# Gated sliding-window attention and pooling block with Winograd-form matrix products

A Trainium2 kernel in Tile, and a series of changes to it. Each change is traced through the code, then its result is given.

The kernel multiplies 1024-wide matrices as two-by-two blocks with Winograd sums (`B11`, `T1` to `T4` and the rest), each operand split into a high and a low F32R part, and handles the 2048 tokens as two stages `s` of 1024. In `attention` a loop over steps `n` issues score, transpose and value matmuls, while the generator `filling` puts the block products of other projections between them. Work that belongs to a step is queued with `later` and issued by `run_coming` in the order of the step and of `len(coming)` at queueing; `take_p` and `take_wide` use it for the moving sums of the pooling branch. `Ordered` keeps the instructions issued through it in program order on each engine, Tile adds the semaphores, and a tile keeps its slot until its last reader. Raw blocks and their sums pass through DRAM stores such as `pin_d`, which `keep_raw` and `sums_to` fill and `set_steps` fetches.

## The inputs

The reference program's inputs, by name, type and shape:

~~~text
x: float32 [1, 2048, 1024]
c: float32 [1, 1024]
rel_bias: float32 [32, 16]
w_ada: float32 [1, 1024, 3072]
b_ada: float32 [1, 3072]
w_in: float32 [1, 1024, 6400]
sinks: float32 [1, 16]
w_pool_mix: float32 [1, 4, 256, 256]
pool_scale: float32 [1, 1024]
w_attn_proj: float32 [1, 1024, 1024]
w_pool_proj: float32 [1, 1024, 1024]
w_out: float32 [1, 1024, 1024]
ln_gain: float32 [1, 1024]
ln_bias: float32 [1, 1024]
~~~

## The kernel

This version passes the check below. Parts that the changes do not touch are left out, as marked.

~~~python
import math
from contextlib import ExitStack
from itertools import cycle
import numpy as np
import concourse.bass as bass
import concourse.tile as tile
from concourse import mybir
from concourse.masks import make_identity
from concourse._compat import with_exitstack
F32 = mybir.dt.float32
F32R = mybir.dt.float32r
AF = mybir.ActivationFunctionType
ALU = mybir.AluOpType
PSUM = bass.MemoryType.PSUM
DRAM = bass.MemoryType.DRAM
P = 128
D = 1024
S = 2048
KT = D // P
CH = 512
NCH = S // CH
NB = CH // P
HEADS = 16
HD = 64
WIN = 128
BUCKETS = 32
MAX_DIST = 128
BIG = 1.0e30
ALPHA = 2.0 ** 0.25
EPS = 1e-5
POOL_W = (2, 4, 8, 16)
ET = 256
WIDE = 64
TQ, TK, TV, TAG, TPG, TMA, TMP = 0, 8, 9, 10, 18, 26, 34
# ... lines 35 to 43 left out
    def __init__(self, tc, engine):
        self.tc, self.engine = tc, engine
    def __getattr__(self, name):
        op = getattr(self.engine, name)
        return lambda *args, **kw: self.tc.keep_in_program_order(op(*args, **kw))
# ... lines 49 to 71 left out
):
    nc = tc.nc
    pe, act, dve, pool, sp = (Ordered(tc, e) for e in (nc.tensor, nc.scalar, nc.vector, nc.gpsimd, nc.sync))
    dp = ctx.enter_context(tc.tile_pool(name="dp", bufs=1, space=DRAM))
    cp = ctx.enter_context(tc.tile_pool(name="cp", bufs=1))
    ps = ctx.enter_context(tc.tile_pool(name="ps", bufs=1, space=PSUM))
    wp = ctx.enter_context(tc.tile_pool(name="wp", bufs=1))
    def set_tile(pl, n):
        return pl.tile([P, 4, 2, CH], F32R, tag=f"set_{n}", name=f"set_{n}")
    sets = {n: set_tile(cp, n) for n in ("B11", "T1", "B21")}
    ident = cp.tile([P, P], F32, name="ident")
    mod = cp.tile([P, 24], F32, name="mod")
    nsink = cp.tile([P, HEADS], F32, name="nsink")
    psc = cp.tile([P, KT], F32, name="psc")
    carry = cp.tile([P, KT, 16], F32, name="carry")
    fix = cp.tile([P, 4, 16], F32, name="fix")
    mhalf = cp.tile([P, 1], F32, name="mhalf")
    warm = cp.tile([P, 1], F32, name="warm")
    own = cp.tile([P, 2, P], mybir.dt.int8, name="own")
    mask = cp.tile([P, P], F32, name="mask")
    wmix_d = dp.tile([KT, P, KT, P], F32, name="wmix_d")
    k_d = dp.tile([2, P, 2, P + 2 * CH], F32, name="k_d")
    v_d = dp.tile([2, P, 2 * NB, P], F32, name="v_d")
    k_end_d = dp.tile([P, 2, P], F32, name="k_end_d")
    v_end_d = dp.tile([P, P], F32, name="v_end_d")
    v_last_d = dp.tile([P, P], F32, name="v_last_d")
    dv_d = dp.tile([2, P, 2 * NB, P], F32, name="dv_d")
    e_d = dp.tile([HEADS, ET], F32, name="e_d")
    e_rep = dp.tile([P, HEADS, ET], F32, name="e_rep")
    gate_d = dp.tile([KT, P], F32, name="gate_d")
    set_names = ("B11", "T1", "T2", "B21", "T3", "B22", "T4", "B12")
    KEPT = ("T1", "T2", "T3", "B22")
    def set_store(name):
        return {n: dp.tile([2, P, 2, CH], F32, name=f"{name}_{n}") for n in set_names}
# ... lines 106 to 109 left out
    gates_d = {n: dp.tile([2, KT, 2, P, CH], F32, name=f"{n}_d") for n in ("ag", "pg", "ma", "mp")}
    wide_d = dp.tile([KT, 2, P, CH], F32, name="wide_d")
    y_d = dp.tile([2, KT, 2, P, CH], F32, name="y_d")
    def cols(t, n):
        return t[:, n * CH : (n + 1) * CH]
    def as32(ap):
        return ap.bitcast(F32)
    def low(engine, dst, src, hi):
        engine.tensor_tensor(dst, src, as32(hi), ALU.subtract)
    def mm(*args, **kw):
        pe.matmul(*args, **kw)
    def mm3(acc, whi, wlo, uhi, ulo, start, stop, **kw):
        mm(acc, whi, uhi, start=start, stop=False, **kw)
        mm(acc, whi, ulo, start=False, stop=False, **kw)
        mm(acc, wlo, uhi, start=False, stop=stop, **kw)
    stage_ps = []
    def bank(tag="mm"):
        if tag == "mm":
            return ps.tile([P, CH], F32, tag=tag, bufs=4, name=tag)
        pl, bufs = stage_ps[-1]
        return pl.tile([P, CH], F32, tag=tag, bufs=bufs[tag], name=tag)
    class Pools:
        def __init__(self, name, lg=2, pt=1, pv=1, **bufs):
            self.name, self.bufs, self.turns = name, bufs, {}
            self.banks = {"lg": lg, "pt": pt, "pv": pv}
        def __enter__(self):
            self.stack = ExitStack()
            self.t = self.stack.enter_context(tc.tile_pool(name=self.name, bufs=1, reuse_waits="tile"))
            banks = tc.tile_pool(name=f"{self.name}_ps", bufs=1, space=PSUM, reuse_waits="tile")
            stage_ps.append((self.stack.enter_context(banks), self.banks))
            return self
        def __exit__(self, *e):
            self.stack.close()
        def weights(self):
            return wp.tile([P, 4, CH], F32, tag="W", bufs=2, name="W")
        def last(self, own):
            return (self.t if own else wp).tile([P, CH], F32, tag="A22", bufs=2, name="A22")
        def split(self):
            return wp.tile([P, D], F32R, tag="wset", bufs=4, name="w_set")
        def turn_of(self, ring):
            return next(self.turns[ring]) if ring in self.turns else None
        def spare(self, dt=F32, ring="spare"):
# ... lines 152 to 154 left out
            return self.t.tile([P, D], dt, tag="spare", bufs=self.bufs["spare"], name="spare")
        def c(self, name="c", dt=F32, tag="c"):
            return self.t.tile([P, CH], dt, tag=tag, bufs=self.bufs[tag], name=name)
        def p(self, name):
            return self.c(name, tag="p")
# ... lines 160 to 168 left out
    def put(q, store, name, i, src):
        q.dma_start(store[name][i // 2, :, i % 2, :], src)
    def sums_to(ph, store, i, load, work=None, eng=pool):
        b = []
        def x(r, c):
            return b[r][:, c * CH : (c + 1) * CH]
        def fetch():
            b.extend((ph.spare(), ph.spare()))
            b.reverse()
            for r in (1, 0):
                load(b[r], r)
        def sub(out, a, c):
            return lambda: eng.tensor_tensor(x(*out), x(*a), x(*c), ALU.subtract)
        todo = [(0, fetch)]
        if work:
            todo += [(4, lambda: work(b[0], 0)), (5.5, lambda: work(b[1], 1))]
        made = [("B11", (0, 0)), ("B21", (1, 0)), ("B22", (1, 1))] if work else []
        puts = [(5 + 0.6 * n, *x) for n, x in enumerate(made)]
        at = 7.5 if work else 4
        for out, a, c, name in (
            ((0, 1), (0, 1), (0, 0), "T1"),
            ((1, 1), (1, 1), (0, 1), "T2"),
            ((1, 0), (1, 0), (1, 1), "T4"),
            ((0, 0), (1, 1), (0, 0), "T3"),
        ):
            todo.append((at, sub(out, a, c)))
            puts.append((at + 2.5, name, out))
            at += 1.5
        for at, name, z in puts:
            todo.append((at, lambda name=name, z=z: put(sp, store, name, i, x(*z))))
        return sorted(todo, key=lambda t: t[0])
    def load_raw(store, i):
        def load(x, r):
            for c in range(2):
                sp.dma_start(cols(x, c), store[(("B11", "B12"), ("B21", "B22"))[r][c]][i // 2, :, i % 2, :])
        return load
    class Quad:
        def __init__(self, srcs, consume, ahead=None):
            self.srcs, self.consume, self.ahead = srcs, consume, ahead
        def load(self, ph, own, q=nc.sync, e=nc.gpsimd):
            self.w, self.a22 = ph.weights(), ph.last(own)
            x = self.w
# ... lines 211 to 221 left out
        def load_raw(self, ph):
            self.w, self.a22 = ph.weights(), ph.last(False)
            sp.dma_start(self.a22, self.srcs[1][:, CH:])
            sp.dma_start(self.w[:, 0::3, :], by_two(self.srcs[0]))
        def sum1(self, e):
            e.tensor_tensor(self.w[:, 1, :], self.w[:, 2, :], self.a22, ALU.add)
# ... lines 228 to 231 left out
        def late(self, e=nc.gpsimd):
            x = self.w
            e.tensor_tensor(x[:, 3, :], x[:, 3, :], x[:, 1, :], ALU.subtract)
        def first(self):
            return self.w[:, 0:2]
        def second(self):
            return self.w[:, 1::2]
        def third(self):
            return self.w[:, 2:4]
        def block(self, name):
            if name == "T4":
                return self.a22
            return self.w[:, {"B11": 0, "T1": 1, "T2": 1, "B21": 3, "T3": 2, "B22": 3}[name], :]
    def halves(hi, lo):
        return [(hi[:, x * CH : (x + 1) * CH], lo[:, x * CH : (x + 1) * CH]) for x in range(2)]
    def by_two(t):
        return t.rearrange("p (a c) -> p a c", a=2)
    def pair_split(ph, raw, a=nc.scalar, d=nc.vector):
        hi, lo = ph.split(), ph.split()
        a.copy(by_two(hi), raw)
        low(d, by_two(lo), raw, by_two(hi))
        return halves(hi, lo)
    def half_split(ph, raw):
        s = ph.split()
        hi, lo = s[:, 0:CH], s[:, CH:]
        nc.scalar.copy(hi, raw)
        low(nc.vector, lo, raw, hi)
        return hi, lo
    def product(acc, w, name, first=False, i0=0, i1=4):
        t = sets[name]
        hi, lo = w
# ... lines 263 to 272 left out
    def front(ph, q, tick, w=None, then=None):
# ... lines 274 to 282 left out
        return a, b, None, None
    def back(ph, grp, opened, nxt, own, tick):
        st = []
        for q in grp:
# ... lines 287 to 317 left out
        def ask(q):
            defer(1, lambda: q.load(ph, own, nc.sync, None))
            defer(3, lambda: q.sum1(nc.gpsimd))
# ... lines 321 to 396 left out
    def defer(ticks, f):
        due.append((now[0] + ticks, len(due), f))
# ... lines 399 to 426 left out
    def steps(hooks, groups, start, todo):
        sizes = [5 * len(g) + 2 * len(n) for g, n in zip(groups, groups[1:] + [[]])]
        for offset, f in todo:
            gi, at = 0, int(start + offset)
            while at >= sizes[gi]:
                at -= sizes[gi]
                gi += 1
            hooks.setdefault((gi, at), []).append(f)
    PLAN = (
# ... lines 436 to 438 left out
    SPLIT_AT = (2, 3, 4, 5, 8, 9, 11, 12, 13, 14, 15, 16, 17, 18)
    FETCH_AT = {"B11": -2, "T1": -1, "T2": 3, "B21": 8, "T3": 10, "B22": 12, "T4": 13}
    def set_steps(ph, store):
        todo = []
        def raw(name, half):
            return as32(sets[name][:, 2 * half : 2 * half + 2, 1, :])
        def fetch(name, half):
            sp.dma_start(raw(name, half), store[name][half])
        def split(name, half):
            t = sets[name][:, 2 * half : 2 * half + 2]
            act.copy(t[:, :, 0, :], raw(name, half))
            low(dve, t[:, :, 1, :], raw(name, half), t[:, :, 0, :])
        for at, (_, name, half) in zip(SPLIT_AT, PLAN):
            todo.append((FETCH_AT[name], lambda n=name, h=half: fetch(n, h)))
            todo.append((at, lambda n=name, h=half: split(n, h)))
# ... lines 454 to 464 left out
    def kv_quad(s):
# ... lines 466 to 473 left out
                take_k(ph, s, t, src)
            else:
                vt = ph.c("vt")
                nc.scalar.copy(vt, src)
                vts.append((t, vt))
        def turn(ph, i):
            turn_v(ph, s, *sorted(vts, key=lambda v: v[0])[i])
        return Quad((win[TK], win[TV]), consume), turn
    qs = {}
    def take_q(m, t, src, a=nc.scalar, d=nc.vector):
        x = qs[m, t] = qs_tile(m % 2, t)
        for h in range(2):
            r = h * HD
            a.activation(x[r : r + HD, h, :], src[r : r + HD, :], AF.Copy, scale=-0.125)
        for h in range(2):
            r, o = h * HD, (1 - h) * HD
            d.scalar_tensor_tensor(
                x[o : o + HD, h, :], src[r : r + HD, :], -0.125, as32(x[r : r + HD, h, :]), ALU.mult, ALU.subtract
            )
    def q_quad(m):
        return Quad((win[TQ + m], win[TQ + m + 1]), lambda ph, mi, t, src: take_q(m + mi, t, src))
    def mix_quad(m):
        return Quad((mix_row(m), mix_row(m + 1)), None)
    def raw_mix_quad(m):
        def consume(ph, mi, t, src):
            x = ph.c("sig")
            nc.scalar.copy(x, src)
            if t:
# ... lines 502 to 504 left out
    def mix_row(m):
        return wmix_d[m].rearrange("p k d -> p (k d)")
    def gate_quad(s, name, base, m, kind):
        def consume(ph, mi, t, src):
            g = ph.c("sig")
            if kind:
                nc.scalar.activation(g, src, AF.Silu)
                if kind == "scaled":
                    nc.vector.tensor_scalar(g, g, psc[:, m + mi : m + mi + 1], None, ALU.mult)
            else:
                nc.scalar.copy(g, src)
            defer(2, lambda: sp.dma_start(gates_d[name][s, m + mi, t], g))
        return Quad((win[base + m], win[base + m + 1]), consume)
    def wide(ph, i):
        return ph.t.tile([P, D], F32, tag=f"wide{i}", bufs=1, name=f"wide{i}")
    def gates_ahead(name, s, m, raw):
        g = {}
        def ahead(ph, turn):
            for mi, t in (((0, 0), (1, 1)), ((0, 1), (1, 0)))[turn]:
                x = g[mi, t] = ph.c("g")
                sp.dma_start(x, gates_d[name][s, m + mi, t])
                if raw:
                    wait = {(0, 0): 2, (1, 1): 3, (0, 1): 2, (1, 0): 4}[mi, t]
                    defer(wait, lambda x=x: nc.scalar.activation(x, x, AF.Sigmoid))
        return g, ahead
    unused = []
    def use_up(left=0):
        while len(unused) > left:
            unused.pop(0)()
    def two_behind(use):
        def consume(ph, mi, t, src):
# ... lines 536 to 538 left out
    def attn_quad(s, m):
        g, ahead = gates_ahead("ma", s, m, True)
        def consume(ph, mi, t, src):
            k = m + mi
            if k not in ta:
                ta[k] = wide(ph, k)
            dve.tensor_tensor(ta[k][:, t * CH : (t + 1) * CH], src, g.pop((mi, t)), ALU.mult)
        return Quad((wap[m], wap[m + 1]), two_behind(consume), ahead)
    def pool_quad(s, m):
# ... lines 548 to 560 left out
    def norm_row(ph, row, z):
        def small(name):
            return ph.t.tile([P, 1], F32, tag=name, bufs=2, name=name)
        total, mean, down, rs = (small(x) for x in ("total", "mean", "down", "rs"))
        def sums():
            act.activation(z, z, AF.Copy, accum_out=total)
# ... lines 567 to 570 left out
        def power():
            dve.tensor_scalar(rs, rs, 1.0 / D, EPS, ALU.mult, ALU.add)
            pool.tensor_tensor(rs, rs, mhalf, ALU.pow)
            dve.scalar_tensor_tensor(z, z, mean, vec["gain"], ALU.subtract, ALU.mult)
        def scale():
            dve.scalar_tensor_tensor(z, z, rs, vec["lnb"], ALU.mult, ALU.add)
        def store():
# ... lines 578 to 586 left out
    def last_stats(row, n, zn):
        nc.vector.bn_stats(carry[:, row - 12, 6 * n : 6 * n + 6], zn)
# ... lines 589 to 603 left out
    def y_row(row):
        return y_d[row // 8, :, row // 4 % 2, :, row % 4 * P : (row % 4 + 1) * P].rearrange("k p q -> p k q")
# ... lines 606 to 621 left out
    def turn_v(ph, s, t, vt):
        vtp = bank(("pt", "pv")[t]).rearrange("p (b a d) -> p b a d", b=NB, a=2)
        for b in range(NB):
            pe.transpose(vtp[:, b].rearrange("p a d -> p (a d)"), vt[:, b * P : (b + 1) * P], ident)
        whole, steps = (ph.c(x).rearrange("p (b a d) -> p b a d", b=NB, a=2) for x in ("vw", "vs"))
        nc.scalar.copy(whole, vtp)
        nc.gpsimd.tensor_tensor(steps[:, 1:], whole[:, 1:], whole[:, 0 : NB - 1], ALU.subtract)
        if v_last:
            last = v_last[0][:, 0:P].rearrange("p (a d) -> p a d", a=2)
            nc.gpsimd.tensor_tensor(steps[:, 0], whole[:, 0], last, ALU.subtract)
            v_last.clear()
        else:
            nc.scalar.copy(steps[:, 0], whole[:, 0])
        if t == 0:
            last = ph.c("vl")
            v_last.append(last)
            nc.scalar.copy(last[:, 0:P], whole[:, NB - 1].rearrange("p a d -> p (a d)"))
        elif s == 0:
            sp.dma_start(v_last_d, whole[:, NB - 1].rearrange("p a d -> p (a d)"))
        for full, src, stored, first in ((vv, vtp, v_d, 1), (take_dv(t), steps, dv_d, 0)):
            blocks = slice(first + NB * t, first + NB * (t + 1))
            to = slice(NB * t, NB * (t + 1))
            for kv in range(2):
                dst = ph.c("v1", F32R).rearrange("p (b d) -> p b d", b=NB) if kv else full[:, blocks]
                nc.scalar.copy(dst[:, :, 0:HD], src[:, :, kv, :])
                low(nc.vector, dst[:, :, HD:], src[:, :, kv, :], dst[:, :, 0:HD])
                if kv:
                    sp.dma_start(stored[s, :, to], as32(dst))
                elif s == 0 and t == 1 and first:
                    sp.dma_start(v_end_d, as32(dst[:, NB - 1]))
    def take_dv(t):
        nonlocal dv
        if t == 0:
            dv = kvp.tile([P, 2 * NB, P], F32R, tag="dv", name="dv")
        return dv
    def take_k(ph, s, t, kp):
        c0 = P + t * CH
        for kv in range(2):
            rows = slice(kv * HD, kv * HD + HD)
            dst = kvp.tile([P, 2, CH], F32R, tag="dv", name="k1") if kv else kk[:, :, c0 : c0 + CH]
# ... lines 662 to 673 left out
    def bias_rows():
        room = cp.tile([P, 4 * D], F32, tag="set_T2", name="head_T2")
# ... lines 676 to 678 left out
        for b in range(BUCKETS):
# ... lines 680 to 687 left out
            )
        pool.tensor_copy(et[:, P:], et[:, 0:P])
        pool.dma_start(e_d, et)
    def spread_bias(j):
        act.dma_start(e_rep[:, 2 * j : 2 * j + 2, :], e_d[2 * j : 2 * j + 2, :].partition_broadcast(P))
    def attention(ph, s, fills, post, opened):
        tp = ph.t
        run_due(True)
        quads = [q for _, _, q in fills] + post
        K = len(fills)
        wanted = {f[:2] for f in plans[1][1]}
        def ld(name, src, bufs):
            x = tp.tile([P, CH], F32, tag=name, bufs=bufs, name=name)
            sp.dma_start(x, src)
            return x
        def bias_tile(j):
            bt = tp.tile([P, 2, P], F32, tag="bt", bufs=2, name="bt")
            e_src = e_rep[:, 2 * j : 2 * j + 2, :]
            sp.dma_start(bt, bass.AP(e_src.tensor, e_src.offset + P - 1, [[HEADS * ET - 1, P], [ET, 2], [1, P]]))
            return bt
        now_n, coming = [0], []
        def later(n, f):
            coming.append((max(n, now_n[0]), len(coming), f))
        def run_coming(every=False):
            ready = sorted((x for x in coming if every or x[0] <= now_n[0]), key=lambda x: x[:2])
            for x in ready:
                coming.remove(x)
            for x in ready:
                x[2]()
        def pool_tile():
            return tp.tile([P, 16 + CH], F32, tag="vb", bufs=2, name="vb")
        def pool_input(m, acc):
            vb = pool_tile()
            act.copy(vb[:, 16:], acc)
            act.copy(vb[:, 0:16], carry[:, m, :])
            act.copy(carry[:, m, :], acc[:, CH - 16 :])
            return vb
        def pool_sums(m, first_tokens, vb, cur=None, k=1, w_end=None):
            g = m // 2
            w = POOL_W[g]
            cur = cur or vb
            while k < (w_end or w):
                last = 2 * k == w
                lo_t = 16 - (w - 2 * k)
                if last:
                    nx = tp.tile([P, CH], F32, tag="fin", bufs=2, name="fin")
                    dst = nx
                else:
                    nx = tp.tile([P, 16 + CH], F32, tag=f"nxt{k % 3}", bufs=1, name="nxt")
                    dst = nx[:, lo_t:]
                pool.tensor_tensor(dst, cur[:, lo_t:], cur[:, lo_t - k : 16 + CH - k], ALU.add)
                cur, k = nx, 2 * k
            if first_tokens and k == w:
                pool.tensor_tensor(cur[:, 0:16], cur[:, 0:16], fix[:, g, :], ALU.mult)
            return cur, vb[:, 16:]
        pool_free, free_b = [-9, -9], [0]
        def keep_raw(store, m, t, x):
            put(sp, store, (("B11", "B12"), ("B21", "B22"))[m % 2][t], m // 2, x)
        def take_p(m, t, acc):
            n = max(now_n[0], pool_free[1] + 1, pool_free[0] + 3)
            pool_free[:] = pool_free[1], n
            own = (m % 2, t) == (0, 1)
            wait = 2 if own or POOL_W[m // 2] >= 8 else 1
            x = []
            def first():
                x.append(ld("pg", gates_d["pg"][s, m, t], 2))
                x.extend(pool_sums(m, s == 0 and t == 0, pool_input(m, acc)))
            def second():
                pg, p, copied = x
                dve.scalar_tensor_tensor(
                    p, p, 1.0 / POOL_W[m // 2], copied if own else acc, ALU.mult, ALU.subtract
                )
                pool.tensor_tensor(p, p, pg, ALU.mult)
                later(n + wait + 1, lambda: keep_raw(pin_d[s], m, t, p))
            later(n + wait, second)
            if own:
                free_b[0] = n
            if n == now_n[0]:
                first()
            else:
                later(n, first)
        def take_wide(n, m, t):
            x = []
            def load():
                vb = pool_tile()
                sp.dma_start(vb[:, 16:], wide_d[m, t])
                if t:
                    sp.dma_start(vb[:, 0:16], wide_d[m, 0, :, CH - 16 :])
                else:
                    pool.memset(vb[:, 0:16], 0.0)
                x.extend((vb, ld("pg", gates_d["pg"][0, m, t], 2)))
            def first():
                pool_free[:] = pool_free[1], now_n[0]
                x.append(pool_sums(m, t == 0, x[0], w_end=4)[0])
            def rest():
                x.extend(pool_sums(m, t == 0, x[0], x.pop(), 4))
            def second():
                _, pg, p, copied = x
                dve.scalar_tensor_tensor(p, p, 1.0 / POOL_W[m // 2], copied, ALU.mult, ALU.subtract)
                pool.tensor_tensor(p, p, pg, ALU.mult)
            later(n - 1, load)
            later(n, first)
            later(n + 1, rest)
            later(n + 3, second)
            later(n + 4, lambda: keep_raw(pin_d[0], m, t, x[2]))
        def take_gate(name, m, t, src, kept):
            x = src
            if not kept:
                x = tp.tile([P, CH], F32, tag="raw", bufs=1, name="raw")
                act.copy(x, src)
            later(now_n[0], lambda: sp.dma_start(gates_d[name][s, m, t], x))
        def take(x, mi, t, src, kept=False):
            kind, m, _ = fills[x]
            if kind == "mix":
                take_p(m + mi, t, src)
            elif kind == "q":
                n = 8 * (m - 2 + mi) + NB * t + NB - 1
                if kept and n > now_n[0]:
                    later(n, lambda: take_q(m + mi, t, src, act, dve))
                else:
                    take_q(m + mi, t, src, act, dve)
            else:
                take_gate(kind, m + mi, t, src, kept)
        seq = []
        for x in range(K):
            seq += [(x, "T2"), (x, "B21"), (x, "T3"), (x, "B22"), (x + 1, "B11"), (x, "T4"), (x + 1, "T1")]
        seq += [(K + 1, "B11"), (K + 1, "T1")]
        splits = {}
# ... lines 816 to 819 left out
        on_dve = set()
        for x, (kind, m, _) in enumerate(fills):
            if kind == "mix" and POOL_W[m // 2] >= 8:
                on_dve |= {(x, "T3"), (x, "T4"), (x + 1, "T2"), (x + 1, "T3")}
        stores = {}
        def split(i):
            x, name = seq[i]
            q = quads[x]
            again = 0 < x < K and s == 1 and fills[x][:2] in kept
            if name == "B11" and x > 1 and not again:
                q.sum1(pool)
            w = ph.split()
            hi, lo = made[i] = w[:, 0:CH], w[:, CH:]
            if again and name in KEPT:
                sp.dma_start(as32(w), kept[fills[x][:2]][name])
                return
            if 0 < x < K and s == 0 and name in KEPT and fills[x][:2] in wanted:
                d = kept.setdefault(fills[x][:2], {})[name] = dp.tile([P, D], F32, name=f"kept_{x}_{name}")
                stores[max(i - 1, 0)] = lambda: sp.dma_start(d, as32(w))
            act.copy(hi, q.block(name))
            low(dve if name == "T1" or (x, name) in on_dve else pool, lo, q.block(name), hi)
            if name == "T1":
                q.mid(pool)
            elif name == "B21" and not again:
                q.late(pool)
        def begun(i):
            x, name = seq[i]
            if i in stores:
                stores.pop(i)()
            if name == "T1":
                st[x][1] = bank()
                if x < K:
                    later(free_b[0], lambda: seed(x))
                    if free_b[0] < now_n[0]:
                        run_coming()
            if name == "B11":
                st[x] = [bank(), None, None, None]
                if x + 1 < K and s and fills[x + 1][:2] in kept:
                    quads[x + 1].load_raw(ph)
                elif x < K:
# ... lines 860 to 867 left out
        def ended(i):
# ... lines 869 to 872 left out
            if name == "T1":
                p5 = st[x][3] = tp.tile([P, CH], F32, tag="p5", bufs=2, name="p5")
# ... lines 875 to 883 left out
        def close():
            while closing:
                x, name = closing.pop()
                _, b, c, p5 = st[x]
                dve.tensor_tensor(b if name == "T2" else p5, c, p5, ALU.add)
        def filling():
            for i, (x, name) in enumerate(seq):
                begun(i)
                if name in ("T3", "T4"):
                    close()
                w = made.pop(i)
                acc = st[x][{"B11": 0, "B21": 0, "T1": 1, "B22": 1}.get(name, 2)]
                for k in range(4):
                    product(acc, w, name, name in ("B11", "T1"), k, k + 1)
                    if k == 3 and x < K and name in ("T2", "T3"):
                        closing.append((x, name))
                    yield
                ended(i)
        def score_mms(j, b, q, x):
            k0 = P if s == 0 and b == 0 else 0
            lg = bank("lg").rearrange("p (h k) -> p h k", h=2)
            for h in range(2):
                for hl in range(2):
                    mm(
                        lg[:, h, k0:],
                        x[:, h, q * P : (q + 1) * P],
                        kk[:, hl, b * P + k0 : (b + 2) * P],
                        start=hl == 0,
                        stop=hl == 1,
                    )
            return lg, k0
        def own_turned(out, x):
            m = mask.rearrange("p (a b q) -> p a b q", a=1, b=1).to_broadcast([P, 2, 2, P])
            dve.tensor_tensor(out, as32(x), m, ALU.mult)
        def turn_mms(L):
            pt = bank("pt")[:, 0 : 2 * P].rearrange("p (h q) -> p h q", h=2)
            for h in range(2):
                pe.transpose(pt[:, h, :], L[:, h, 0:P], ident)
            return pt
        def value_mms(pv, b, px, pm):
            todo = [(x[:, u], m[:, b]) for x, m in ((px, dv if pm is None else vv), (pm, dv)) if x is not None for u in range(2)]
            for n, (x, m) in enumerate(todo):
                mm(pv, m, x, start=n == 0, stop=n == len(todo) - 1)
        def o_part(o, bb, h):
            return o[h * HD : (h + 1) * HD, bb * P : (bb + 2) * P].rearrange("p (u q) -> p u q", u=2)
        def copy_parts(o, bb, pv):
            for h in range(2):
                act.copy(o_part(o, bb, h), pv[(1 - h) * HD : (2 - h) * HD, :, h, :])
        def add_parts(o, bb, pv):
            for h in range(2):
                to = o_part(o, bb, h)
                dve.tensor_tensor(to, pv[h * HD : (h + 1) * HD, :, h, :], to, ALU.add)
        N = KT * 2 * NB
        U = 2 * NB
# ... lines 938 to 944 left out
        p5 = st[0][3] = tp.tile([P, CH], F32, tag="p5", bufs=2, name="p5")
        act.copy(p5, st[0][1])
        for j in splits.get(-1, ()):
            split(j)
        def sums_between(n0, i):
            for offset, f in [(0, rooms), *sums_to(ph, ain_d[s], i, load_raw(ain_d[s], i), eng=dve)]:
                later(n0 + math.ceil(offset / 2), f)
        def rooms():
            ph.turns["spare"] = iter([kvp.tile([P, D], F32, tag=f"qs0{t}", name=f"room{t}") for t in range(2)])
        for i, n0 in enumerate((39, 55, 61)):
            sums_between(n0, i)
        if s:
            for n, x in zip((8, 11, 14, 24, 27, 41, 45, 48), ((m, t) for m in range(4, KT) for t in range(2))):
                take_wide(n, *x)
        fill = filling()
        lgs, exps, Ls, pvs, outs, ags, pend, pend_o = {}, {}, {}, {}, {}, {}, {}, {}
        total, done = 4 * len(seq), 0
        for n in range(N + 3):
            now_n[0] = n
            j, t, b = n // U, n // NB % 2, n % NB
            if n < N:
                lgs[n] = score_mms(j, n % U, b, qs[j, t])
            pt = None
            if n - 2 in Ls:
                L, k0 = Ls.pop(n - 2)
                pt = turn_mms(L)
            if n - 3 in pend:
                if n % 2:
                    pair = bank("pv").rearrange("p (u h q) -> p u h q", u=2, h=2)
                pvs[n - 3] = pair
                value_mms(pair[:, (n - 3) % 2], (n - 3) % U, *pend.pop(n - 3))
            if n - 1 in exps:
                sm = exps[n - 1][2]
                dve.reciprocal(sm, sm)
            close()
            if n - 3 in pvs:
                pv = pvs.pop(n - 3)
                jj, tt, bb = (n - 3) // U, (n - 3) // NB % 2, (n - 3) % NB
                if bb == 0:
                    outs[jj, tt] = tp.tile([P, CH], F32, tag="o", bufs=2, name="o")
                if bb == 1:
                    ags[jj, tt] = ld("ag", gates_d["ag"][s, jj, tt], 1)
                if bb % 2:
                    pend_o[n - 3] = outs[jj, tt], bb - 1, pv
            if n - 1 in exps:
                E, e0, sm = exps[n - 1]
                for h in range(2):
                    act.activation(E[:, h, 0:P], E[:, h, 0:P], AF.Copy, scale=sm[:, h : h + 1])
            if pt is not None:
                px = tp.tile([P, 2, 2, P], F32R, tag="pth", bufs=1, name="px")
# ... lines 995 to 997 left out
            if n < N:
                lg, c0 = lgs.pop(n)
                L = tp.tile([P, 2, P + 4], F32, tag="L", bufs=3, name="L")
                nm = tp.tile([P, 2], F32, tag="nm", bufs=4, name="nm")
                sm = tp.tile([P, 2], F32, tag="sm", bufs=4, name="sm")
                act.copy(L[:, :, P], nsink[:, 2 * j : 2 * j + 2])
                if c0:
                    dve.memset(lg[:, :, 0:P], BIG)
                dve.copy_predicated(lg[:, :, 0:P], own, lg[:, :, P:])
                for h in range(2):
                    dve.tensor_tensor_reduce(
# ... lines 1009 to 1026 left out
            if pt is not None:
                low(dve, px[:, 1], pt, px[:, 0])
                pm = None
                if not k0:
                    pm = tp.tile([P, 2, 2, P], F32R, tag="ptl", bufs=1, name="pm")
# ... lines 1032 to 1085 left out
    def fold_parts(ph, g):
# ... lines 1087 to 1093 left out
        def split(half):
            if half == 0:
                for n in ("mhi", "mlo"):
                    m.append(ph.t.tile([P, CH], F32R, tag="mix", bufs=2, name=n))
# ... lines 1098 to 1130 left out
    def modulate(u, k):
        act.activation(u, u, AF.Identity, bias=mod[:, k : k + 1], scale=mod[:, KT + k : KT + k + 1])
# ... lines 1133 to 1138 left out
        def row(name, *ms):
            return [g[name, m] for m in ms]
# ... lines 1141 to 1162 left out
    def head(ph, plan0):
        ct = ph.t.tile([P, KT], F32, tag="ct", bufs=1, name="ct")
        sg = ph.t.tile([P, KT], F32, tag="sg", bufs=1, name="sg")
        cb = ph.t.tile([P, D], F32, tag="cb", bufs=1, name="cb")
        kq, kk_room, vv_room = rooms_of("head")
        early = [cp.tile([P, 4 * D], F32, tag=f"set_{n}", name=f"head_{n}") for n in ("B22", "T3", "T4")]
# ... lines 1169 to 1181 left out
        xs, ts, sums, starts = {}, {}, {}, []
        def load(k):
            for w, m in zip(ws[k], (k, KT + k)):
                sp.dma_start(w, (wadat if m < KT else wada)[m])
# ... lines 1186 to 1204 left out
        def shifts(k):
            dve.tensor_tensor(mod[:, k : k + 1], mod[:, k : k + 1], sums[k][:, 0:1], ALU.add)
# ... lines 1207 to 1209 left out
        def minus(dst, a, b):
            dve.tensor_tensor(dst, a, b, ALU.subtract)
        def parts(name, i, src):
            split_set(name, i, src, eng=(act, dve))
        def b_parts(k):
            parts("B11" if k < 4 else "B21", k % 4, xs[k][0])
# ... lines 1216 to 1227 left out
        def t2_parts(k):
            parts("T2", k - 4, ts[k - 4])
# ... lines 1230 to 1233 left out
        def clear(c):
            mm(c, starts[0][0][0][:, 0:P], sets["B11"][:, 0, 0, :], start=True, stop=True, skip_group_check=True)
# ... lines 1236 to 1364 left out
    def turned(hooks, turn, gi):
        for i in range(2):
            hooks.setdefault((gi, 1 + 2 * i), []).append(lambda i=i: turn(i))
    def first_phase(ph, plan0, opened, cb, rest):
        groups, fills, _, turn = plan0
        hooks = {}
        def at(group, pos, f):
            hooks.setdefault((group, pos), []).append(f)
        for g in range(4):
            steps(hooks, groups, (9, 17, 25, 33)[g], fold_parts(ph, g))
        turned(hooks, lambda i: turn(ph, i), 4)
        for j in range(KT):
            at(j // 2, 3 + 5 * (j % 2), lambda j=j: spread_bias(j))
        for i in range(4):
            ks = (i, 4 + i)
            todo = sums_to(
                ph,
                u1_d,
                i,
                lambda x, r, ks=ks: sp.dma_start(x, xt[1, ks[r]]),
                lambda x, r, ks=ks: modulate(x, ks[r]),
            )
            steps(hooks, groups, (5, 18, 31, 47)[i], todo)
        for i in range(8):
            steps(hooks, groups, 6 + 4 * i, gate_modulation(ph, 2 * KT + i, cb))
        at(3, 0, lambda: ph.turns.clear())
        at(0, 4, lambda: groups[0][1].late(dve))
        for n, f in zip((4, 6), rest):
            at(0, n, f)
        opened_by = [q for _, _, q in fills[:2]]
        return ring(ph, groups, opened, hooks, opened_by, lambda tick: [front(ph, opened_by[0], tick)])
    def second_phase(ph, opened, post, plan1):
        groups, fills, _, turn = plan1
        cb = ph.t.tile([P, D], F32, tag="cb", bufs=1, name="cb")
        hooks = {}
        def gate_rows():
            nc.scalar.dma_start(gate_d.rearrange("k p -> p k"), mod[:, 16:24], allow_slow_non_contiguous=True)
            nc.scalar.dma_start(cb, gate_d.rearrange("k p -> (k p)").partition_broadcast(P))
        def load_wo(x, k):
            for n in range(2):
                sp.dma_start(cols(x, n), wout[k, n])
        side = []
        for raw, i in ((ain_d[0], 3), *((pin_d[0], i) for i in range(2))):
            side.append(sums_to(ph, raw, i, load_raw(raw, i)))
        for i in range(4):
            ks = (i, 4 + i)
            side.append(sums_to(
                ph,
                wo_d,
                i,
                lambda x, r, ks=ks: load_wo(x, ks[r]),
                lambda x, r: dve.tensor_tensor(x, x, cb, ALU.mult),
            ))
        ahead, hooks = hooks, {}
        for start, todo in zip((14, 18, 22, 26, 30, 35, 43), side):
            for offset, f in todo:
                at = int(start + offset) - 14
                hooks.setdefault((at // 14, at % 14), []).append(f)
        later_hooks, hooks = hooks, ahead
        hooks.setdefault((0, 2), []).append(gate_rows)
        planned(hooks, ph, u1_d, True)
        opened = ring(ph, [post], opened, hooks, groups[0], lambda tick: [front(ph, q, tick) for q in groups[0]])
        hooks = later_hooks
        planned(hooks, ph, None, False)
        hooks.setdefault((2, 0), []).append(lambda: ph.turns.clear())
        turned(hooks, lambda i: turn(ph, i), 4)
        opened_by = [q for _, _, q in fills[:2]]
        return ring(ph, groups, opened, hooks, opened_by, lambda tick: [front(ph, opened_by[0], tick)])
    def pairs(make):
        return [[make(m), make(m + 2)] for m in (0, 4)]
    rooms = {}
    kept = {}
    kk = vv = dv = None
    def rooms_of(name, dt=F32):
        q = [kvp.tile([P, D], dt, tag=f"qs{i // 2}{i % 2}", name=f"{name}_qs{i}") for i in range(4)]
        k = kvp.tile([P, 2 * (P + 2 * CH)], F32, tag="kk", name=f"{name}_kk")
        v = kvp.tile([P, (2 * NB + 1) * P], F32, tag="vv", name=f"{name}_vv")
        return q, k, v
    def place_kv(ph):
        nonlocal kk, vv
        ph.turns.clear()
        kk = kvp.tile([P, 2, P + 2 * CH], F32R, tag="kk", name="kk")
        vv = kvp.tile([P, 2 * NB + 1, P], F32R, tag="vv", name="vv")
    def qs_tile(mi, t):
        return kvp.tile([P, 2, CH], F32R, tag=f"qs{mi}{t}", name=f"qs{mi}{t}")
    def cols2(t, n):
        return t[:, n * D : (n + 1) * D]
    kv_stack = ExitStack()
    kvp = kv_stack.enter_context(tc.tile_pool(name="kvp", bufs=1))
    def late_sets(pl, *names):
        for n in names:
            sets[n] = set_tile(pl, n)
    plans = [gate_quads(s) for s in range(2)]
    with Pools("g0", spare=2, p=2, c=5) as ph:
        started = head(ph, plans[0])
        kq, k, v = rooms_of("first", F32R)
        rooms["fold"] = kq[:2]
        ph.turns["fold"] = cycle([cols2(k, n) for n in range(2)])
        ph.turns["gate"] = cycle([cols2(v, 0)])
        ph.turns["spare"] = cycle([None, None, *(as32(x) for x in kq[2:])])
        opened = first_phase(ph, plans[0], *started)
    with Pools("a0", lg=1, pv=2) as ph:
        opened = attention(ph, 0, plans[0][1], plans[0][2], opened)
    with Pools("g1", spare=4, p=2, c=5) as ph:
        kq, k, v = rooms_of("second")
        ph.turns["spare"] = cycle([cols2(k, 0), cols2(k, 1), None, None, *kq])
        opened = second_phase(ph, opened, plans[0][2], plans[1])
    with Pools("a1", lg=1, pv=2) as ph:
        opened = attention(ph, 1, plans[1][1], plans[1][2], opened)
    kv_stack.close()
    ta, vec = {}, {}
    with Pools("mix", spare=4, p=2, c=8) as ph:
        for k in range(4, KT):
            ta[k] = wide(ph, k)
        phases = [([plans[1][2]], None)]
        for s in range(2):
            phases.append((pairs(lambda m, s=s: attn_quad(s, m)), ain_d[s]))
            phases.append((pairs(lambda m, s=s: pool_quad(s, m)), pin_d[s]))
        outs = [out_quad(k) for k in range(0, S // P, 2)]
        phases.append(([outs[i : i + 2] for i in range(0, 8, 2)], wo_d))
        every = [(i, gi) for i, (groups, _) in enumerate(phases) for gi in range(len(groups))]
        sides = [{} for _ in phases]
        jobs = [(0, pin_d[0], 2), (4, pin_d[0], 3), (15, ain_d[1], 3), *((25 + 14 * i, pin_d[1], i) for i in range(4))]
        for start, raw, i in jobs:
            for offset, f in sums_to(ph, raw, i, load_raw(raw, i)):
                at = int(start + offset)
                i, gi = every[at // 14]
                sides[i].setdefault((gi, at % 14), []).append(f)
        for i, (groups, store) in enumerate(phases):
            hooks = sides[i]
            if i:
                planned(hooks, ph, store, False)
            after, nxt = None, []
            if i + 1 < len(phases):
                planned(hooks, ph, phases[i + 1][1], True, groups=groups)
# ... lines 1500 to 1514 left out
_INS = ['xt', 'xr', 'c', 'ccol', 'relT', 'wadat', 'wada', 'bada', 'win', 'wpt', 'sinks', 'mix', 'pscale', 'wap', 'wpp', 'wout', 'gain', 'lnb']
_OUT = (S, D)
def kernel(**inputs):
    import concourse.bacc as _bacc
    import concourse.tile as _tile
    from concourse.bass_utils import run_bass_kernel_spmd as _run
    a = {k: np.asarray(v) for k, v in inputs.items()}
    x = a["x"][0]
    wi = a["w_in"][0]
    def m_tiles(w, order=range(KT)):
        return w.reshape(KT, P, -1, P)[list(order)].transpose(2, 1, 0, 3).reshape(-1, P, D)
# ... lines 1526 to 1549 left out
    for name in _INS:
        v = np.ascontiguousarray(laid[name])
        arrays[f"in_{name}_dram"] = v
        args.append(nc.dram_tensor(f"in_{name}_dram", v.shape, mybir.dt.from_np(v.dtype), kind="ExternalInput").ap())
    args.append(nc.dram_tensor("out_0_dram", _OUT, F32, kind="ExternalOutput").ap())
# ... lines 1555 to 1559 left out
~~~

## The check

Each version is built for the chip and then run in the instruction-level simulator with its race detector on. The run must end, and the outputs must be finite and agree with the reference within bounds. A version can fail by a data race (a PSUM bank conflict among them), a semaphore race, a deadlock, NaN or inf, wrong values, a read of memory that it has not written, or a refusal by the build. The simulator fills memory that was never written with NaN and refuses most reads of bytes that still belong to an earlier tile. Tile gives a tile its slot at its first write; tiles of one tag take their slots in the order in which the code first writes them, while other ready work may be reordered; a deadlock over slots is found when the kernel is built.

## Change 1, to the kernel above

~~~diff
--- before.py
+++ after.py
@@ -737,7 +737,7 @@
                     dst = nx[:, lo_t:]
                 pool.tensor_tensor(dst, cur[:, lo_t:], cur[:, lo_t - k : 16 + CH - k], ALU.add)
                 cur, k = nx, 2 * k
-            if first_tokens and k == w:
+            if s == 0 and t == 0:
                 pool.tensor_tensor(cur[:, 0:16], cur[:, 0:16], fix[:, g, :], ALU.mult)
             return cur, vb[:, 16:]
         pool_free, free_b = [-9, -9], [0]
@@ -746,8 +746,8 @@
         def take_p(m, t, acc):
             n = max(now_n[0], pool_free[1] + 1, pool_free[0] + 3)
             pool_free[:] = pool_free[1], n
+            wait = 1 if POOL_W[m // 2] < 8 else 2
             own = (m % 2, t) == (0, 1)
-            wait = 2 if own or POOL_W[m // 2] >= 8 else 1
             x = []
             def first():
                 x.append(ld("pg", gates_d["pg"][s, m, t], 2))
~~~

The change makes `pool_sums` apply `fix` when `s == 0 and t == 0` instead of `first_tokens and k == w`, and lets `wait` in `take_p` depend on `POOL_W` alone. Two things are to be checked: whether the `s` and `t` that `pool_sums` sees select exactly the finished sums of the first tokens for both callers, and whether `second` finds its operands intact at the new `wait`.

`pool_sums` takes `m, first_tokens, vb, cur, k, w_end`, so the `s` and `t` it now tests belong to `attention`: `s` is the stage, and `t` is what `j, t, b = n // U, n // NB % 2, n % NB` last assigned, the half of the current score step. The `t` of `take_p` or `take_wide` is not visible there.

`take_wide` is called only under `if s:`, so with `s` equal to 1, yet it pools the first 1024 tokens (`pin_d[0]`) for m from 4 to 7 and passes `t == 0` as `first_tokens`. The new test is false in all eight calls. `cur[:, 0:16]` of each (m, 0) is never multiplied by `fix[:, g, :]`, and `second` scales sums that reach into the zeros of `pool.memset(vb[:, 0:16], 0.0)` by plain 1/8 or 1/16.

For `take_p` in stage 0 the test follows the half of the score step and not the half that was taken, so nothing makes it match there either.

For `own` with m 0 or 2, `wait` falls from 2 to 1. `first` fills `x` at n, `second` unpacks it at n + 1, and Tile keeps `vb` for that read, so this place holds. The first tokens of at least the four tiles (m, 0) of `take_wide` reach `pin_d[0]` uncorrected.

Verdict: it gives wrong values.

Result: the version gave wrong values.

~~~text
output 0 (1, 2048, 1024): relative error 3.563e-02 (under 2e-2 is asked for); farthest at (0, 0, 490): -12.553616523742676 for 0.19115027785301208
~~~

## Change 2, to the kernel above

~~~diff
--- before.py
+++ after.py
@@ -789,7 +789,7 @@
             later(n, first)
             later(n + 1, rest)
             later(n + 3, second)
-            later(n + 4, lambda: keep_raw(pin_d[0], m, t, x[2]))
+            later(n + 4, lambda: keep_raw(pin_d[0], m, t, x[3]))
         def take_gate(name, m, t, src, kept):
             x = src
             if not kept:
~~~

The change makes the last step of `take_wide` store `x[3]` to `pin_d[0]` where it stored `x[2]`. Two things are to be checked: whether the fourth entry of `x` is the tile in which `second` leaves the gated pooling result, and whether the slot behind that entry still belongs to it when the store at `n + 4` reads it.

`load` makes `x` the list vb, pg. `first` appends the partial sums as a third entry. `rest` calls `x.extend(pool_sums(m, t == 0, x[0], x.pop(), 4))`: the partial sums are popped, and the pair `cur, vb[:, 16:]` is added, so `x` is vb, pg, p, copied. `second` unpacks it in that order and writes only `p`, first the scaled sums minus `copied`, then the product with `pg`. The gated result is `x[2]`; `x[3]` is the view `vb[:, 16:]`, the projection as it was loaded from `wide_d`.

That view belongs to a `vb` tile, and the store is one more reader of it, so Tile keeps its slot until the store at n + 4. No instruction between writes those columns. The read meets live bytes of the right tile, and this place holds.

`keep_raw` thus puts the unpooled, ungated input into `B11`, `B12`, `B21` and `B22` of `pin_d[0]`, indices 2 and 3, for m from 4 to 7 and both halves `t`. The mix stage multiplies these blocks, so tokens 0 to 1023 come out wrong.

Verdict: it gives wrong values.

Result: the version gave wrong values.

~~~text
output 0 (1, 2048, 1024): relative error 5.267e-01 (under 2e-2 is asked for); farthest at (0, 685, 62): -15.393823623657227 for 13.123710632324219
~~~

## Change 3, to the kernel above

~~~diff
--- before.py
+++ after.py
@@ -480,16 +480,20 @@
             turn_v(ph, s, *sorted(vts, key=lambda v: v[0])[i])
         return Quad((win[TK], win[TV]), consume), turn
     qs = {}
+    def q_high(x, src, h, a):
+        r = h * HD
+        a.activation(x[r : r + HD, h, :], src[r : r + HD, :], AF.Copy, scale=-0.125)
+    def q_low(x, src, h, d):
+        r, o = h * HD, (1 - h) * HD
+        d.scalar_tensor_tensor(
+            x[o : o + HD, h, :], src[r : r + HD, :], -0.125, as32(x[r : r + HD, h, :]), ALU.mult, ALU.subtract
+        )
     def take_q(m, t, src, a=nc.scalar, d=nc.vector):
         x = qs[m, t] = qs_tile(m % 2, t)
         for h in range(2):
-            r = h * HD
-            a.activation(x[r : r + HD, h, :], src[r : r + HD, :], AF.Copy, scale=-0.125)
+            q_high(x, src, h, a)
         for h in range(2):
-            r, o = h * HD, (1 - h) * HD
-            d.scalar_tensor_tensor(
-                x[o : o + HD, h, :], src[r : r + HD, :], -0.125, as32(x[r : r + HD, h, :]), ALU.mult, ALU.subtract
-            )
+            q_low(x, src, h, d)
     def q_quad(m):
         return Quad((win[TQ + m], win[TQ + m + 1]), lambda ph, mi, t, src: take_q(m + mi, t, src))
     def mix_quad(m):
@@ -740,25 +744,30 @@
             if first_tokens and k == w:
                 pool.tensor_tensor(cur[:, 0:16], cur[:, 0:16], fix[:, g, :], ALU.mult)
             return cur, vb[:, 16:]
-        pool_free, free_b = [-9, -9], [0]
+        pool_free, free_b, taken = [-9, -9], [0], set()
         def keep_raw(store, m, t, x):
             put(sp, store, (("B11", "B12"), ("B21", "B22"))[m % 2][t], m // 2, x)
         def take_p(m, t, acc):
             n = max(now_n[0], pool_free[1] + 1, pool_free[0] + 3)
             pool_free[:] = pool_free[1], n
             own = (m % 2, t) == (0, 1)
-            wait = 2 if own or POOL_W[m // 2] >= 8 else 1
+            acc_in_psum = t == 0
+            wait = 3 if POOL_W[m // 2] >= 8 and m % 2 == t == 1 else 2
             x = []
             def first():
-                x.append(ld("pg", gates_d["pg"][s, m, t], 2))
                 x.extend(pool_sums(m, s == 0 and t == 0, pool_input(m, acc)))
+            def gate():
+                x.append(ld("pg", gates_d["pg"][s, m, t], 3))
             def second():
-                pg, p, copied = x
+                p, copied, pg = x
                 dve.scalar_tensor_tensor(
                     p, p, 1.0 / POOL_W[m // 2], copied if own else acc, ALU.mult, ALU.subtract
                 )
-                pool.tensor_tensor(p, p, pg, ALU.mult)
-                later(n + wait + 1, lambda: keep_raw(pin_d[s], m, t, p))
+                pool.tensor_tensor(pg, p, pg, ALU.mult)
+                later(n + wait + 1, lambda: keep_raw(pin_d[s], m, t, pg))
+            if t == 1 and not acc_in_psum:
+                taken.add(n + wait)
+            later(n + wait - 1, gate)
             later(n + wait, second)
             if own:
                 free_b[0] = n
@@ -775,17 +784,21 @@
                     sp.dma_start(vb[:, 0:16], wide_d[m, 0, :, CH - 16 :])
                 else:
                     pool.memset(vb[:, 0:16], 0.0)
-                x.extend((vb, ld("pg", gates_d["pg"][0, m, t], 2)))
+                x.append(vb)
+            def gate():
+                x.append(ld("pg", gates_d["pg"][0, m, t], 3))
             def first():
                 pool_free[:] = pool_free[1], now_n[0]
                 x.append(pool_sums(m, t == 0, x[0], w_end=4)[0])
             def rest():
                 x.extend(pool_sums(m, t == 0, x[0], x.pop(), 4))
             def second():
-                _, pg, p, copied = x
+                _, p, copied, pg = x
                 dve.scalar_tensor_tensor(p, p, 1.0 / POOL_W[m // 2], copied, ALU.mult, ALU.subtract)
-                pool.tensor_tensor(p, p, pg, ALU.mult)
-            later(n - 1, load)
+                pool.tensor_tensor(pg, p, pg, ALU.mult)
+            taken.add(n + 3)
+            later(n - 2, load)
+            later(n + 2, gate)
             later(n, first)
             later(n + 1, rest)
             later(n + 3, second)
@@ -793,7 +806,7 @@
         def take_gate(name, m, t, src, kept):
             x = src
             if not kept:
-                x = tp.tile([P, CH], F32, tag="raw", bufs=1, name="raw")
+                x = tp.tile([P, CH], F32, tag="pg", bufs=3, name="raw")
                 act.copy(x, src)
             later(now_n[0], lambda: sp.dma_start(gates_d[name][s, m, t], x))
         def take(x, mi, t, src, kept=False):
@@ -802,8 +815,21 @@
                 take_p(m + mi, t, src)
             elif kind == "q":
                 n = 8 * (m - 2 + mi) + NB * t + NB - 1
-                if kept and n > now_n[0]:
-                    later(n, lambda: take_q(m + mi, t, src, act, dve))
+                if kept:
+                    n = max(n, now_n[0] + 1)
+                    def room():
+                        qs[m + mi, t] = qs_tile((m + mi) % 2, t)
+                    later(n, room)
+                    halves = [0, 1]
+                    def next_half():
+                        if now_n[0] not in taken:
+                            taken.add(now_n[0])
+                            h = halves.pop(0)
+                            q_high(qs[m + mi, t], src, h, act)
+                            q_low(qs[m + mi, t], src, h, dve)
+                        if halves:
+                            later(now_n[0] + 1, next_half)
+                    later(n, next_half)
                 else:
                     take_q(m + mi, t, src, act, dve)
             else:
@@ -953,8 +979,9 @@
             ph.turns["spare"] = iter([kvp.tile([P, D], F32, tag=f"qs0{t}", name=f"room{t}") for t in range(2)])
         for i, n0 in enumerate((39, 55, 61)):
             sums_between(n0, i)
+            taken.update(range(n0 + 2, n0 + 6))
         if s:
-            for n, x in zip((8, 11, 14, 24, 27, 41, 45, 48), ((m, t) for m in range(4, KT) for t in range(2))):
+            for n, x in zip((8, 11, 14, 23, 25, 28, 45, 47), ((m, t) for m in range(4, KT) for t in range(2))):
                 take_wide(n, *x)
         fill = filling()
         lgs, exps, Ls, pvs, outs, ags, pend, pend_o = {}, {}, {}, {}, {}, {}, {}, {}
~~~

The change splits `take_q` into scheduled halves, loads `pg` later as the gated product's destination, shares its three slots with `raw`, and retimes `take_p` and `take_wide`. Two things are to be checked: whether `src` stays held until `next_half` has filled both halves of `qs` before `score_mms` reads them, and whether the `x[2]` that `take_wide` stores is the gated product.

`next_half` starts, where its formula lies ahead, at step 8 * (m - 2 + mi) + NB * t + NB - 1, which is 13 steps before `score_mms` first reads that `qs` tile, and queues itself again until `halves` is empty. Both halves read `src`, and Tile keeps the slot behind it until the last of these reads. The circle is not here.

In `take_wide` `load` leaves `x` as vb, `rest` makes it vb, p, copied, and `gate` at n + 2 appends pg. The gated product is written to `pg`, which is `x[3]`. The unchanged store takes `x[2]`, the view `vb[:, 16:]`: raw input, so the values are wrong too, but the build comes first.

That store also holds `vb` until n + 4. For n of 23, 25 and 28 the loads fall on steps 21, 23 and 26 and the first two stores on 27 and 29. At step 26 both `vb` slots are held. The third load waits for a slot on `sp`, which keeps program order, and the stores that would free one stand behind it. Neither can proceed.

Verdict: it deadlocks.

Result: the version deadlocked.

~~~text
DeadlockException: Deadlock detected!
Tile vb_9824 (needed by I-9825, InstDMACopy from kernel.py::48) is waiting for a slot of tag 'vb' (without tag= or offset=, a tile's tag is its name) of pool 'a1' (bufs=2); all of that tag's slots are held by vb_9493, vb_9629.
If the tiles on a line above must be live at the same time, raise bufs= for their tag or give some of them another tag.
  line 1582, in kernel: with _tile.TileContext(nc) as tc:
~~~

## Change 4, to the kernel above

~~~diff
--- before.py
+++ after.py
@@ -1463,13 +1463,14 @@
         ph.turns["gate"] = cycle([cols2(v, 0)])
         ph.turns["spare"] = cycle([None, None, *(as32(x) for x in kq[2:])])
         opened = first_phase(ph, plans[0], *started)
-    with Pools("a0", lg=1, pv=2) as ph:
+    with Pools("a0") as ph:
         opened = attention(ph, 0, plans[0][1], plans[0][2], opened)
     with Pools("g1", spare=4, p=2, c=5) as ph:
         kq, k, v = rooms_of("second")
         ph.turns["spare"] = cycle([cols2(k, 0), cols2(k, 1), None, None, *kq])
+        ph.turns["pooling"] = v, kvp.tile([P, D], F32, tag="dv", name="second_dv")
         opened = second_phase(ph, opened, plans[0][2], plans[1])
-    with Pools("a1", lg=1, pv=2) as ph:
+    with Pools("a1") as ph:
         opened = attention(ph, 1, plans[1][1], plans[1][2], opened)
     kv_stack.close()
     ta, vec = {}, {}
@@ -1484,10 +1485,9 @@
         phases.append(([outs[i : i + 2] for i in range(0, 8, 2)], wo_d))
         every = [(i, gi) for i, (groups, _) in enumerate(phases) for gi in range(len(groups))]
         sides = [{} for _ in phases]
-        jobs = [(0, pin_d[0], 2), (4, pin_d[0], 3), (15, ain_d[1], 3), *((25 + 14 * i, pin_d[1], i) for i in range(4))]
-        for start, raw, i in jobs:
+        for n, (raw, i) in enumerate([(ain_d[1], 3), *((pin_d[1], i) for i in range(4))]):
             for offset, f in sums_to(ph, raw, i, load_raw(raw, i)):
-                at = int(start + offset)
+                at = int(11 + 14 * n + offset)
                 i, gi = every[at // 14]
                 sides[i].setdefault((gi, at % 14), []).append(f)
         for i, (groups, store) in enumerate(phases):
~~~

The change gives both attention stages two `lg` banks and one `pv` bank, adds a `pooling` entry to `ph.turns`, and shortens and retimes the mix stage's `sums_to` jobs. Two things are to be checked: whether each `pv` pair is read out before the next pair's first write needs its bank, and whether `T1` to `T4` of every `pin_d[0]` index are written before being fetched.

`bank("pv")` is called on odd `n`; the pair is filled on that step and the next even one, where `pend_o` takes it over. With one `pv` bank Tile makes the next pair's first write wait for every read of the old one, so no value can be overwritten early. Two `lg`, one `pt`, one `pv` and four `mm` banks are the eight that PSUM has.

`T1` to `T4` of a store are written by the `put` calls of `sums_to`. For `pin_d[0]`, `second_phase` lists `(pin_d[0], i) for i in range(2)`, indices 0 and 1. `sums_between` in `attention` serves only `ain_d[s]`, and `keep_raw` writes only the four raw blocks. Indices 2 and 3 stood in the mix stage's `jobs`; the new list has only `ain_d[1]` and `pin_d[1]`.

Index i lands in `store[name][i // 2, :, i % 2, :]`, so 2 and 3 are the whole of `T1[1]`. `set_steps` fetches `store[name][half]`; `B11` was written by `keep_raw`, but `T1` of half 1 brings in 128 * 2 * 512 elements that nothing has written, all NaN.

Verdict: it produces NaN or inf.

Result: the version produced NaN or inf.

~~~text
NonfiniteError: pin0_T1_122 has 131072 nan elements, 100%
~~~
